# Two gated FFNs around forgetting attention and a gated linear recurrence

A Trainium2 kernel in Tile, and a series of changes to it. Each change is traced through the code, then its result is given.

The kernel runs a gated FFN, a layer norm, a mixer and a second gated FFN; most fp32 products are made from `hi` and `lo` parts by `mm3`, and the large ones use a seven-product scheme over half blocks. In the mixer, `parts` splits sums and differences of the x1 rows into operands, and eight units of seven products each, with weights streamed by `fetch_w`, feed the recurrence, `q` and `k`. Attention then steps through heads and query tiles while `piece()` adds the recurrent output into rows of `acc` that `open_row` reloads from `x1_d`. Tiles of one tag share slots, and later tenants take the slots of released ones. Tile supplies the data and slot waits; `issue_behind` and `issue_after` add edges that fix only the order of issue.

## The inputs

The reference program's inputs, by name, type and shape:

~~~text
x: float32 [1, 1024, 1024]
ffn1_w_gate: float32 [1, 1024, 4096]
ffn1_w_up: float32 [1, 1024, 4096]
ffn1_w_down: float32 [1, 4096, 1024]
ln1_g: float32 [1, 1024]
ln1_b: float32 [1, 1024]
w_in: float32 [1, 1024, 2568]
b_forget: float32 [1, 8]
conv_w: float32 [1, 4, 512]
conv_b: float32 [1, 512]
rg_wa: float32 [1, 8, 64, 64]
rg_ba: float32 [1, 8, 64]
rg_wx: float32 [1, 8, 64, 64]
rg_bx: float32 [1, 8, 64]
lru_lambda: float32 [1, 512]
w_out: float32 [1, 1024, 1024]
ln2_g: float32 [1, 1024]
ln2_b: float32 [1, 1024]
ffn2_w_gate: float32 [1, 1024, 4096]
ffn2_w_up: float32 [1, 1024, 4096]
ffn2_w_down: float32 [1, 4096, 1024]
ln3_g: float32 [1, 1024]
ln3_b: float32 [1, 1024]
~~~

## The kernel

This version passes the check below. Parts that the changes do not touch are left out, as marked.

~~~python
import math
from contextlib import ExitStack, contextmanager, nullcontext
import concourse.bass as bass
import concourse.tile as tile
from concourse import mybir
from concourse._compat import with_exitstack
from concourse.masks import make_identity
F32 = mybir.dt.float32
F32R = mybir.dt.float32r
I32 = mybir.dt.int32
AF = mybir.ActivationFunctionType
ALU = mybir.AluOpType
PSUM = bass.MemoryType.PSUM
DRAM = bass.MemoryType.DRAM
P = 128
D = 1024
T = 1024
FF = 4096
KT = D // P
NT = T // P
H = 512
FOX = 512
HEADS = 8
Q_OFF, K_OFF, V_OFF, LX_OFF, LG_OFF, FG_OFF = 0, 512, 1024, 1536, 2048, 2560
ALPHA = 2.0 ** 0.25
EPS = 1e-5
VW = 256 + 2 * HEADS
PRODUCTS = {
# ... lines 29 to 36 left out
GELU_C = math.sqrt(2.0 / math.pi)
LINE = 64
ENGINES = {mybir.EngineType.PE, mybir.EngineType.DVE, mybir.EngineType.Activation}
EDGE = 56
def f32(ap):
    return ap.bitcast(F32)
OPERANDS = "11", "t1", "22", "t2", "21", "t4", "t3"
UNITS = [(a + c * P, b + c * P) for c in range(4) for a, b in ((LX_OFF, LG_OFF), (Q_OFF, K_OFF))]
UNIT_ORDER = "11", "21", "t2", "t1", "t3", "22", "t4"
def unsplit(row, half):
    return row[:, half * H:(half + 1) * H].rearrange("p (k t) -> p k t", t=P)
class Block:
    def __init__(self, ctx, tc):
# ... lines 50 to 52 left out
        def pool(name, bufs=1, **kw):
            return ctx.enter_context(tc.tile_pool(name=name, bufs=bufs, **kw))
        self.edge = pool("edge", side="right")
        self.edge.tile([P, EDGE], F32, name="edge")
# ... lines 57 to 62 left out
        self.ident = self.const.tile([P, P], F32, name="ident")
        make_identity(nc, self.ident)
        self.eps = self.const.tile([P, 1], F32, name="eps")
        nc.vector.memset(self.eps, EPS)
    @contextmanager
    def pool(self, name, bufs=1, **kw):
        with self.tc.tile_pool(name=self.nm(name), bufs=bufs, reuse_waits="tile", **kw) as p:
            yield p
    @contextmanager
    def banks(self):
        with self.pool("bank", 6, space=PSUM) as ps, self.pool("sum", 2, space=PSUM) as xs:
            self.sum_bank = lambda: xs.tile([P, H], F32, tag="x", name=self.nm("x"))
            yield lambda: ps.tile([P, H], F32, tag="b", name=self.nm("b"))
    def issue_behind(self, later, earlier):
        self.tc.add_manual_dep(later.ins, earlier.ins.name, mybir.DependencyInfo(mybir.DependencyClass.NoSync, mybir.DependencyReason.DATA),
                               reason="issue_behind")
# ... lines 79 to 84 left out
    def row(self):
        return self.rowp.tile([P, D], F32, tag="row", name=self.nm("row"))
# ... lines 87 to 92 left out
    def scale_acc(self, i):
        self.nc.scalar.activation(self.acc[i], self.acc[i], AF.Copy, scale=ALPHA)
    @contextmanager
    def psum(self):
        with self.pool("psS", 2, space=PSUM) as self.psS, self.pool("psA", 4, space=PSUM) as self.psA:
            yield
    def nm(self, s):
        self.n += 1
        return f"{s}_{self.n}"
    def s_tile(self):
        return self.psS.tile([P, 2, H], F32, tag="s", name=self.nm("s"))
    def s_banks(self):
        s = self.s_tile()
        return iter([s[:, 0, :], s[:, 1, :]]).__next__
    def a_tile(self):
        return self.psA.tile([P, H], F32, tag="a", name=self.nm("a"))
    def raw(self, shape):
        return self.rawp.tile(shape, F32, tag="raw", name=self.nm("raw"))
    def split(self, src, shape, pool, tag):
        nc = self.nc
        hi = pool.tile(shape, F32R, tag=tag, name=self.nm("hi"))
        lo = pool.tile(shape, F32R, tag=tag, name=self.nm("lo"))
# ... lines 115 to 117 left out
    def split_ws(self, src, k):
        hi, lo = (self.wsp.tile([P, 4 * VW], F32R, tag="ws", name=self.nm("w"))[:, 0:D].rearrange("p (k c) -> p k c", k=k) for _ in range(2))
        self.nc.scalar.copy(hi, src)
        self.nc.vector.tensor_tensor(lo, src, f32(hi), ALU.subtract)
        return hi, lo
    def mm3(self, out, lhs, rhs, first, last, goes_on=False):
        mm = self.nc.tensor.matmul
        (ah, al), (bh, bl) = lhs, rhs
# ... lines 126 to 128 left out
    def open_xT(self, pool, half):
        self.xT[half] = [[pool.tile([P, 4, H], F32R, tag=f"w{2 * n + l}", name=self.nm("xT")) for l in range(2)] for n in range(2)]
    def x_parts(self, half, k):
        return tuple(t[:, k % 4, :] for t in self.xT[half][k // 4])
# ... lines 133 to 143 left out
    def load_gb(self, g, b, gb):
        for t, v in zip(gb, (g, b)):
            self.fetch(t, bass.AP(tensor=v.tensor, offset=v.offset, ap=[[0, P], [1, D]]))
        self.gb = gb
    def layer_norm(self, i, done=None):
        nc, v, gb = self.nc, self.nc.vector, self.gb
        a = self.acc[i]
        st = self.small.tile([P, 2, 6], F32, tag="st", name=self.nm("st"))
        for j in range(2):
            v.bn_stats(st[:, j, :], a[:, j * H:(j + 1) * H])
        s = self.small.tile([P, 8], F32, tag="ln", name=self.nm("ln"))
# ... lines 155 to 166 left out
    def project(self, out, w, half, wsl=slice(0, P)):
        for k in range(KT):
            self.mm3(out, (w[0][:, k, wsl], w[1][:, k, wsl]), self.x_parts(half, k), k == 0, k == KT - 1)
# ... lines 170 to 181 left out
    def open_blocks(self, pool, names):
        for n in names:
            t = tuple(pool.tile([P, KT if n == "1" else 4, H], F32R, name=self.nm("A" + n)) for _ in range(2))
# ... lines 185 to 203 left out
    def prepare(self, jobs, wsp, ap):
# ... lines 205 to 207 left out
        def fetch():
            src = next(specs, None)
            if src is not None:
                t = ap.tile([P, 2 * P], F32, tag="aux", name=self.nm("aux"))
# ... lines 212 to 214 left out
        def keep(to, src):
            t = wsp.tile([P, 4, P], F32R, tag="ws", name=self.nm("ws")).rearrange("p a f -> p (a f)").rearrange("p (l k f) -> p l k f", l=2, f=src.shape[-1])
# ... lines 217 to 220 left out
        def less(x, y):
            v.tensor_tensor(x, x, y, ALU.subtract)
# ... lines 223 to 271 left out
    def mixer_jobs(self, w_in):
        view = w_in.rearrange("(k p) f -> p k f", p=P)
        self.wq_d = self.dram.tile([len(UNITS), len(UNIT_ORDER), P, 2, 2, 2 * P], F32, name="wq_d")
        self.wv_d = self.dram.tile([2, KT, P, 2, 2 * P], F32, name="wv_d")
# ... lines 276 to 283 left out
    def gu_views(self, *ws):
        return [w.rearrange("(k p) f -> p k f", p=P) for w in ws]
    def first_raws(self, *ws):
        raws = [self.raw([P, KT, 2 * P]) for _ in ws]
        def load(half):
            ks = slice(4 * half, 4 * half + 4)
            for r, w in zip(raws, self.gu_views(*ws)):
                self.nc.sync.dma_start(r[:, ks, :], w[:, ks, 0:2 * P])
        return raws, load
    def gate_up(self, wg, wu, h_d, rows, bank, tp, wsp, raws=None, later=None, aside=None, ready=None, steps=None):
        nc, v = self.nc, self.nc.vector
        A = self.A
        def block(dt=F32):
            return wsp.tile([P, 4, P], dt, tag="ws", name=self.nm("ws"))
        def two_blocks():
            return block(F32R), block(F32R)
        def parts(src, to=None):
            hi, lo = to or two_blocks()
            nc.scalar.copy(hi, src)
            v.tensor_tensor(lo, src, f32(hi), ALU.subtract)
            return hi, lo
        def less(x, y):
            t = tp.tile([P, 4, P], F32, tag="t", name=self.nm("t"))
            v.tensor_tensor(t, x, y, ALU.subtract)
            return t
        def quarters(r):
            return r[:, 0:4, 0:P], r[:, 0:4, P:], r[:, 4:KT, 0:P], r[:, 4:KT, P:]
# ... lines 311 to 323 left out
        def first_pair(g, u):
# ... lines 325 to 336 left out
            def place(name, j):
                return tuple(x[:, :, j * P:(j + 1) * P] for x in A[name])
            def fill(m, n, src):
                m.w[n] = homes[n, m] if (n, m) in homes else two_blocks()
                put(m.w[n], src)
# ... lines 342 to 375 left out
            def add_two(m):
                v.tensor_tensor(m.c[0], two[m], m.s1, ALU.add)
            def put_22(*js):
                for j in js:
                    put(place("22", j), a22[j])
# ... lines 381 to 411 left out
            def s2(j):
                v.tensor_tensor(s[j], s[j], a11[j], ALU.subtract)
                put(place("s2", j), s[j])
            def s3(j):
                v.tensor_tensor(t21[j], a11[j], t21[j], ALU.subtract)
                put(place("s3", j), t21[j])
# ... lines 418 to 452 left out
            def s4(j):
                v.tensor_tensor(s[j], a12[j], s[j], ALU.subtract)
                put(place("s4", j), s[j])
            def add_seven(m):
                v.tensor_tensor(m.c[3], m.sum, m.s5, ALU.add)
                v.tensor_tensor(m.c[2], m.c[2], m.sum, ALU.add)
# ... lines 459 to 477 left out
        def ready_pair(g, u):
            both = g, u
            r1, r2 = rows[0:4], rows[4:NT]
            def place(name, j):
                return tuple(x[:, :, j * P:(j + 1) * P] for x in A[name])
# ... lines 483 to 487 left out
            with self.tc.issue_after(self.mix_load.ins):
# ... lines 489 to 491 left out
                for n in ("t4", "t2"):
                    r = self.rawp.tile([P, 4, 4, P], F32R, tag="raw", name=self.nm("raw"))
# ... lines 494 to 522 left out
            def s2(j):
                v.tensor_tensor(s[j], s[j], unsplit(r1[j], 0), ALU.subtract)
                parts(s[j], place("s2", j))
            def s3(j):
                v.tensor_tensor(t21[j], unsplit(r1[j], 0), t21[j], ALU.subtract)
                parts(t21[j], place("s3", j))
# ... lines 529 to 549 left out
            def add_seven(m):
                v.tensor_tensor(m.c[3], m.sum, m.s5, ALU.add)
                v.tensor_tensor(m.c[2], m.c[2], m.sum, ALU.add)
# ... lines 553 to 557 left out
        class Matrix:
            def __init__(m, rows, s1, u, s5):
                m.w, m.s1, m.u, m.s5 = {}, s1, u, s5
                m.c = [r[:, k * H:(k + 1) * H] for k in range(2) for r in rows]
            def product(m, n, a, x=None, new=False):
                if x is None:
                    x, new = bank(), True
                for k in range(4):
                    self.mm3(x, tuple(t[:, k, :] for t in m.w[n]), tuple(t[:, k, :] for t in A[a]), new and k == 0, k == 3, not new)
                return x
# ... lines 568 to 571 left out
            def two(m):
                v.tensor_tensor(m.c[0], m.product("21", "12"), m.s1, ALU.add)
            def six(m):
                nc.scalar.copy(m.u, m.product("t2", "s2", m.sum))
            def five(m):
                m.z = m.product("t1", "s1")
                nc.scalar.copy(m.s5, m.z)
            def seven(m):
                v.tensor_tensor(m.c[3], m.product("t3", "s3", m.sum), m.s5, ALU.add)
            def three(m):
                v.tensor_tensor(m.c[1], m.product("22", "s4", m.z), m.u, ALU.add)
            def four(m):
                self.last_copy = nc.scalar.copy(m.c[2], m.product("t4", "22", m.sum))
        def silu(g):
            for t in g:
                nc.scalar.activation(t, t, AF.Silu)
        def halves(r):
            return r[:, 0:H], r[:, H:]
        pending = None
        for pair in range(FF // P // 2):
# ... lines 592 to 628 left out
            for m in (gate, up):
# ... lines 630 to 632 left out
                for step in ("two", "six", "five", "seven", "three"):
                    getattr(m, step)()
                    if steps and step in ("two", "five", "three"):
                        with self.tc.issue_after(self.weight_load.ins):
                            next(steps, None)
                def pending(m=m, gate=gate, g=(g0, g1), end=end, last=pair == FF // P // 2 - 1):
                    m.four()
                    if m is gate:
# ... lines 641 to 645 left out
    def down_ffn(self, wd, h_d, ln, order, vp, wp, finish, src, hooks, tail, homes, after=None, bp=None, stored=None):
# ... lines 647 to 649 left out
        with self.pool("dn_gb") as gp, (nullcontext(bp) if bp else self.pool("dn_b")) as bp, self.pool("dn_t", 2) as tp:
# ... lines 651 to 653 left out
            def load(slot):
                if slot >= NQ * len(order):
                    return
                n, q = divmod(slot, NQ)
                idx, (b, c, _), _ = PRODUCTS[order[n]]
                raws[slot] = self.raw([P, 4, H])
                self.fetch(raws[slot], h_d[q][idx].rearrange("f p t -> p f t"))
                for name in (b, c):
                    if name and (name, q) not in blocks:
                        t = blocks[name, q] = places[name].tile([P, 4, H], F32, tag=f"w{q}", name=self.nm("wd"))
                        j = int(name[1]) - 1
                        self.fetch(t, wd_v[int(name[0]) - 1][:, 4 * q:4 * q + 4, j * H:(j + 1) * H])
            def parts(src, home, first):
                if home:
                    t = places[home[0]].tile([P, 4, H], F32R, tag=home[1], name=self.nm("ws"))
                    hi, lo = t[:, 0:2, :], t[:, 2:4, :]
                else:
                    hi, lo = (self.wsp.tile([P, 4 * VW], F32R, tag="ws", name=self.nm("ws"))[:, 0:2 * H]
                              .rearrange("p (k c) -> p k c", k=2) for _ in range(2))
                cast = nc.scalar.copy(hi, src)
                if first:
                    self.issue_behind(self.last_copy, cast)
                self.mark = v.tensor_tensor(lo, src, f32(hi), ALU.subtract)
                return [(hi[:, k, :], lo[:, k, :]) for k in range(2)]
            def operands(n, f):
# ... lines 679 to 684 left out
                if c:
                    t = tp.tile([P, 2, H], F32, tag="t", name=self.nm("t"))
# ... lines 687 to 689 left out
            def product(n, f, t, x, y):
                self.mm3(banks[n][t], tuple(p[:, t * P:(t + 1) * P] for p in x), y, f == 0, f == 4 * NQ - 1)
            def add(n, t, m, j, sign):
                a = self.acc[4 * m + t][:, j * H:(j + 1) * H]
                v.scalar_tensor_tensor(a, banks[n][t], 0.5 * sign, a, op0=ALU.mult, op1=ALU.add)
            def adds(n, t):
                return [lambda c=c: add(n, t, *c) for c in PRODUCTS[order[n]][2]]
            def norm(i):
                self.layer_norm(i)
                if stored:
                    stored(i)
            def rest():
                with self.tc.issue_after(self.mark.ins):
                    finish()
            def open_gb():
                self.load_gb(*ln, [gp.tile([P, D], F32, name=self.nm("gb")) for _ in range(2)])
# ... lines 706 to 710 left out
                def sum_6(q):
                    t = blocks["12", q]
                    v.tensor_tensor(t, blocks["11", q], t, ALU.add)
# ... lines 714 to 738 left out
            for t in range(4):
# ... lines 740 to 745 left out
                else:
                    norm(4 + t)
                    if after:
                        after(4 + t)
                for g in tasks.get((last + 1, t), []):
                    g()
    def log1p_exp_neg_abs(self, pool, x, shape):
        nc = self.nc
        e, z, z2, s = (pool.tile(shape, F32, name=self.nm("lp")) for _ in range(4))
# ... lines 755 to 766 left out
    def mixer_consts(self, conv_w, conv_b, wa, ba, wx, bx, lam, b_forget, w_in):
        nc, c = self.nc, self.const
        self.cw = c.tile([P, 4, 4], F32, name="cw")
        for k in range(4):
            nc.gpsimd.dma_start(self.cw[:, :, k], conv_w[k].rearrange("(c p) -> p c", p=P))
        vecs, four = [], c.tile([P, 4, 4], F32, name="vecs")
# ... lines 773 to 779 left out
        self.sp2 = c.tile([P, 4], F32, name="sp2")
        self.spm4 = c.tile([P, 4], F32, name="spm4")
# ... lines 782 to 787 left out
        self.gate_raw = c.tile([P, 2, P], F32, name="gate_raw")
        nc.gpsimd.memset(self.gate_raw, 0.0)
        self.bf = c.tile([P, HEADS], F32, name="bf")
        nc.gpsimd.dma_start(self.bf, bass.AP(tensor=b_forget.tensor, offset=b_forget.offset, ap=[[0, P], [1, HEADS]]))
        wr = c.tile([P, KT, HEADS], F32, name="wfr")
        nc.gpsimd.dma_start(wr, w_in.rearrange("(k p) f -> p k f", p=P)[:, :, FG_OFF:FG_OFF + HEADS])
        self.fgz = c.tile([P, HEADS, NT], F32, name="fgz")
        self.wf = wr
        self.tri = c.tile([P, P], F32, name="tri")
        self.ones = c.tile([P, P], F32, name="ones")
# ... lines 798 to 823 left out
    def recurrence(self, c, half, us, state, tmp):
        nc, v = self.nc, self.nc.vector
        u, uh, ul = us
        gates = []
        for n in range(2):
            pa = self.a_tile()
            self.mm3(pa, tuple(w[:, n, :] for w in state["w"]), (uh, ul), True, True)
            gates.append(pa)
        t, tg, a, e = tmp("t"), tmp("tg"), tmp("ua"), tmp("ue")
        nc.scalar.activation(t, gates[0], AF.Tanh, bias=self.hba[:, c:c + 1], scale=0.5)
        nc.scalar.activation(tg, gates[1], AF.Tanh, bias=self.hbx[:, c:c + 1], scale=0.5)
        nc.scalar.activation(a, t, AF.Exp, bias=self.spm4[:, c:c + 1], scale=self.spm4[:, c:c + 1])
        nc.scalar.activation(t, t, AF.Tanh, bias=self.sp2[:, c:c + 1], scale=self.sp2[:, c:c + 1])
        v.tensor_scalar(a, a, 0.5, 0.5, op0=ALU.mult, op1=ALU.add)
        v.scalar_tensor_tensor(e, t, 1.0, a, op0=ALU.add, op1=ALU.mult)
        v.scalar_tensor_tensor(e, e, 2.0, a, op0=ALU.subtract, op1=ALU.mult)
        v.scalar_tensor_tensor(a, t, 1.0, e, op0=ALU.subtract, op1=ALU.mult)
        v.scalar_tensor_tensor(tg, tg, 1.0, u, op0=ALU.add, op1=ALU.mult)
        v.tensor_tensor(tg, tg, e, ALU.mult)
        nc.scalar.activation(t, t, AF.Sqrt)
        v.tensor_tensor(tg, tg, t, ALU.mult)
        v.tensor_tensor_scan(e, a, tg, 0.0 if half == 0 else state["h"], ALU.mult, ALU.add)
        if half == 0:
            state["h"] = self.small.tile([P, 1], F32, tag="hc", name=self.nm("hc"))
            v.tensor_copy(state["h"], e[:, H - 1:H])
        return e
    def gated(self, g, e, mix, half):
        nc, v = self.nc, self.nc.vector
        v.scalar_tensor_tensor(g, g, -0.5, e, op0=ALU.mult, op1=ALU.mult)
        hi, lo = (x[:, half * H:(half + 1) * H] for x in mix)
        nc.scalar.copy(hi, g)
        v.tensor_tensor(lo, g, f32(hi), ALU.subtract)
    def forget(self):
# ... lines 857 to 873 left out
        self.cum_d = self.dram.tile([HEADS, T], F32, name="cum_d")
        nc.sync.dma_start(self.cum_d.rearrange("h (i t) -> (h i) t", t=P), ct)
    def first_v_weights(self, g):
        hi, lo = (self.wsp.tile([P, 4, VW], F32R, tag="ws", name=self.nm("wv")) for _ in range(2))
        for l, t in enumerate((hi, lo)):
            self.nc.sync.dma_start(f32(t[:, :, 0:256]), self.wv_d[0, 4 * g:4 * g + 4, :, l].rearrange("k p c -> p k c"))
        ks, f = slice(4 * g, 4 * g + 4), hi[:, :, 256:VW]
        self.nc.scalar.copy(f[:, :, 0:HEADS], self.wf[:, ks, :])
        self.nc.vector.tensor_tensor(f[:, :, HEADS:], self.wf[:, ks, :], f32(f[:, :, 0:HEADS]), ALU.subtract)
        return hi, lo
    def mixer_in(self, w_out, vw, vp, wp):
        nc, v, A = self.nc, self.nc.vector, self.xT
        self.q_d, self.k_d = (self.dram.tile([HEADS // 2, 2, P, T], F32, name=f"{n}_d") for n in "qk")
        self.v_d = self.dram.tile([HEADS, T, P], F32, name="v_d")
        self.mix_lru, self.lru_w = [], []
        ops = {"11": A[0][0], "12": A[0][1], "22": A[1][1]}
        with self.tc.tile_pool(name="lru_t", bufs=1, reuse_waits="tile") as tp, \
                self.tc.tile_pool(name="lru_g", bufs=4, reuse_waits="tile") as gp, \
                self.tc.tile_pool(name="ev", bufs=3, reuse_waits="tile") as ev:
            def tmp(tag, shape=(P, H), dt=F32):
                return tp.tile(list(shape), dt, tag=tag, name=self.nm(tag))
# ... lines 895 to 898 left out
            def v_tile(cc, i):
# ... lines 900 to 912 left out
                hl = ev.tile([P, 4, 2, 64], F32R, tag="ev", name=self.nm("evv"))
                pv = pa[:, 0:256].rearrange("p (h d) -> p h d", h=4)
                for par in range(2):
                    hi, lo = hl[:, par::2, par, :], hl[:, par::2, 1 - par, :]
                    nc.scalar.copy(hi, pv[:, par::2, :])
                    v.tensor_tensor(lo, pv[:, par::2, :], f32(hi), ALU.subtract)
                nc.gpsimd.dma_start(self.v_d[4 * cc:4 * cc + 4, i * P:(i + 1) * P].rearrange("h t d -> t h d"),
                                  f32(hl.rearrange("p h l d -> p h (l d)")))
            def parts(name, j, src):
                js = slice(j * P, (j + 1) * P)
                for hi, lo, x in zip(*(t if isinstance(t, list) else [t] for t in ops[name]), (src[:, 0:2], src[:, 2:4]) if isinstance(ops[name][0], list) else (src,)):
                    self.cast = nc.scalar.copy(hi[:, :, js], x)
                    last = v.tensor_tensor(lo[:, :, js], x, f32(hi[:, :, js]), ALU.subtract)
                    if name == "s1" and j == 0:
                        self.rest = last
            def quarters(j):
                return [unsplit(self.acc[j], h) for h in range(2)], [unsplit(self.acc[4 + j], h) for h in range(2)]
            def sums(j, pts):
                (r10, r11), (r20, r21) = quarters(j)
                nc.scalar.copy(r20, pts[0])
                v.tensor_tensor(r21, pts[1], r20, ALU.add)
                parts("s1", j, r21)
                v.tensor_tensor(r21, r21, r10, ALU.subtract)
                parts("s2", j, r21)
                v.tensor_tensor(r10, r10, r20, ALU.subtract)
                v.tensor_tensor(r11, r11, r21, ALU.subtract)
            def pairs(pool, tag, shape):
                return tuple([pool.tile(shape, F32R, tag=tag, name=self.nm("As"))[:, 0:2 * H if len(shape) == 2 else 2] for _ in range(2)] for _ in range(2))
            def in_two(tiles):
                return tuple([t.rearrange("p (k t) -> p k t", t=H) for t in ts] for ts in tiles)
            def x_op(name, k):
                return tuple(t[k // 2][:, k % 2, :] if isinstance(t, list) else t[:, k, :] for t in ops[name])
            loads, w_ops = iter([(u, n) for u in range(len(UNITS)) for n in range(len(UNIT_ORDER))]), []
            def fetch_w():
                at = next(loads, None)
                if at is not None:
                    t = self.wsp.tile([P, 4 * VW], F32R, tag="ws", name=self.nm("wq"))[:, 0:8 * P]
                    self.row_load = nc.sync.dma_start(f32(t), self.wq_d[at].rearrange("p l h f -> p (l h f)"))
                    if at[0] == 0 and at[1] < 3:
                        self.issue_behind(self.row_load, self.rest)
                    w_ops.append(t.rearrange("p (l k f) -> p l k f", l=2, f=P))
            def product(x, name, new=True):
                w = w_ops.pop(0)
                fetch_w()
                for k in range(4):
                    self.mm3(x, (w[:, 0, k, :], w[:, 1, k, :]), x_op(name, k), new and k == 0, k == 3, not new)
            def unit(c0, c1, c3, then):
                def done(n):
                    for g in then.get(n, []):
                        g()
# ... lines 963 to 973 left out
                done(3)
                product(z, "s1")
                nc.scalar.copy(c3, z)
                done(4)
# ... lines 978 to 985 left out
            def zx_tile():
                return tp.tile([P, H + LINE], F32, tag="zx", name=self.nm("zx"))[:, 0:H + 3]
            def lru_and_qk(c, lru_then, qk_then):
                if c < 2:
                    mix = tuple(self.rowp.tile([P, T], F32R, tag="row", name=self.nm("mix")) for _ in range(2))
                else:
                    t = self.hp.tile([P, 2, T], F32R, tag=f"w{c}", name=self.nm("mix"))
                    mix = t[:, 0, :], t[:, 1, :]
                self.mix_lru.append(mix)
                state = {"w": self.gate_w(c, gp)}
                g = self.raw([P, 4, H])
                zx = zx_tile()
                v.memset(zx[:, 0:3], 0.0)
                def first_conv():
                    state["z"] = self.small.tile([P, 3], F32, tag="zc", name=self.nm("zc"))
                    v.tensor_copy(state["z"], zx[:, H:H + 3])
                    state["u"] = self.conv(c, zx, tmp)
                def gates(half):
                    state["e"] = self.recurrence(c, half, state["u"], state, tmp)
                def out(half):
                    with self.tc.issue_after(self.cast.ins) if c < 2 else nullcontext():
                        self.gated(g[:, half, :], state["e"], mix, half)
                def second_conv(total):
                    y = zx_tile()
                    v.tensor_copy(y[:, 0:3], state["z"])
                    nc.scalar.copy(y[:, 3:], total)
                    state["u"] = self.conv(c, y, tmp)
                    self.gelu_twice(g[:, 1, :], tmp)
                then = {2: [first_conv], 4: [lambda: gates(0)], 6: [lambda: self.gelu_twice(g[:, 0, :], tmp), lambda: out(0)], 7: second_conv}
# ... lines 1015 to 1018 left out
                def store(n, half, src):
                    scale, dst = ((-0.125, self.q_d), (1.0, self.k_d))[n]
                    hi, lo = (ev.tile([P, H], F32R, tag="ev", name=self.nm("ev")) for _ in range(2))
# ... lines 1022 to 1030 left out
            v1 = [self.rawp.tile([P, KT, 256], F32R, tag="raw", name=self.nm("wv")) for _ in range(2)]
            for l, t in enumerate(v1):
                nc.sync.dma_start(f32(t), self.wv_d[1, :, :, l].rearrange("k p c -> p k c"))
            ops["s1"] = in_two(pairs(self.wsp, "ws", [P, 4 * VW]))
            ops["s2"] = tuple(self.hp.tile([P, 4, H], F32R, tag=f"w{l}", name=self.nm("As")) for l in range(2))
            for i in range(4):
# ... lines 1037 to 1050 left out
            ops["s4"] = tuple(wp.tile([P, 4, H], F32R, tag=f"w{l}", name=self.nm("As")) for l in range(2))
            def s4(*js):
                for j in js:
                    parts("s4", j, quarters(j)[0][1])
            w_rows = []
            def load_rows():
                for f in range(4):
                    w_rows.append(vp.tile([P, D], F32, tag=f"w{(f + 1) % 4}", name=self.nm("wout")))
                    with self.tc.issue_after(self.row_load.ins):
                        self.row_load = nc.sync.dma_start(w_rows[f], w_out[FOX + f * P:FOX + (f + 1) * P, :])
            def split_row():
                self.lru_w.append(tuple(t[:, 0, :] for t in self.split_ws(w_rows[len(self.lru_w)].rearrange("p (k c) -> p k c", k=1), 1)))
            for c in range(4):
                lru_and_qk(c, {1: [lambda: s4(0, 1)], 2: [lambda: s4(2)], 3: [lambda: s4(3)]} if c == 0 else {},
                           {3: [self.forget]} if c == 0 else {2: [load_rows], 4: [split_row, split_row], 6: [split_row]} if c == 3 else {})
            split_row()
    def out_w(self, w_out, row0):
        wv = w_out.rearrange("(f p) d -> p f d", p=P)
        for c in range(2):
            r = self.raw([P, 2, D])
            f0 = row0 // P + 2 * c
            self.nc.sync.dma_start(r, wv[:, f0:f0 + 2, :])
            for j in range(2):
                yield tuple(t[:, 0, :] for t in self.split_ws(r[:, j:j + 1, :], 1))
    def attention(self, w_out, mixp, ln, x1_d, normed):
# ... lines 1076 to 1078 left out
        with self.pool("att_p", 3) as pp, self.pool("att_t", 1) as tp, self.pool("att_pt", 6) as ptp, self.pool("att_qk", 2, side="right") as qkp:
            def load(h):
                vt = qkp.tile([P, NT, P], F32R, tag="v", name=self.nm("v"))
                cum = qkp.tile([P, T], F32, tag="cum", name=self.nm("cum"))
                q, kh, kl = (qkp.tile([P, T], F32R, tag=t, name=self.nm(t)) for t in ("q", "kh", "kl"))
                mine = slice(64 * (h % 2), 64 * (h % 2) + 64)
                for j in range(2):
                    rows = slice(64 * j, 64 * j + 64)
                    nc.sync.dma_start(f32(q[rows]), self.q_d[h // 2, j, mine, :])
                    nc.sync.dma_start(f32(kh[rows]), self.k_d[h // 2, 0, mine, :])
                    nc.sync.dma_start(f32(kl[rows]), self.k_d[h // 2, 1, mine, :])
                row = self.cum_d[h:h + 1, :]
                nc.sync.dma_start(cum, bass.AP(tensor=row.tensor, offset=row.offset, ap=[[0, P], [1, T]]))
                v_load = nc.sync.dma_start(f32(vt), self.v_d[h].rearrange("(j p) d -> p j d", p=P))
                if h == 0:
                    self.row_load = v_load
                return q, kh, kl, vt, cum
            sums, inv = self.fgz, self.wf.rearrange("p h i -> p (h i)").rearrange("p (h i) -> p h i", h=HEADS)
            def probs(h, i):
                q, kh, kl, _, cum = heads[h]
                n = (i + 1) * P
                ts = slice(i * P, n)
                s = self.s_tile()
                for bank in range((n + H - 1) // H):
                    c1 = min(max(n - bank * H, 256), H)
                    cols = slice(bank * H, bank * H + c1)
                    mm(s[:, bank, 0:c1], q[:, ts], kh[:, cols], start=True, stop=False)
                    scores = mm(s[:, bank, 0:c1], q[:, ts], kl[:, cols], start=False, stop=True)
                sf = s.rearrange("p b c -> p (b c)")
                p = pp.tile([P, T], F32, tag="p", name=self.nm("p"))
                nc.gpsimd.affine_select(cum[:, ts], cum[:, ts], pattern=[[-1, P]], compare_op=ALU.is_ge, fill=1e30, base=0, channel_multiplier=1)
                m = self.small.tile([P, 4], F32, tag="m", name=self.nm("m"))
                v.tensor_tensor_reduce(p[:, 0:n], sf[:, 0:n], cum[:, 0:n], 1.0, 3e38, ALU.add, ALU.min, m[:, 1:2])
                nc.scalar.activation(p[:, 0:n], p[:, 0:n], AF.Exp, bias=m[:, 1:2], scale=-1.0, accum_out=sums[:, h, i:i + 1])
                if h < LAST:
                    v.reciprocal(m[:, 3:4], sums[:, h, i:i + 1])
                    nc.gpsimd.tensor_scalar(p[:, 0:n], p[:, 0:n], m[:, 3:4], 1.0, op0=ALU.mult, op1=ALU.mult)
                return p, scores
            def to_pT(h, i, p):
                if i % 2:
                    pts[h, i // 2] = [tuple(ptp.tile([P, 4, 256], F32R, tag="pt", name=self.nm("pt")) for _ in range(2))
                                      for _ in range((i + 4) // 4)]
                for g in range((i + 4) // 4):
                    js = range(4 * g, min(4 * g + 4, i + 1))
                    pa = self.a_tile()
                    for j in js:
                        nc.tensor.transpose(pa[:, (j % 4) * P:(j % 4 + 1) * P], p[:, j * P:(j + 1) * P], self.ident)
                    w = len(js)
                    pav = pa.rearrange("p (j t) -> p j t", j=4)[:, 0:w, :]
                    hi, lo = (x[:, 0:w, (i % 2) * P:(i % 2 + 1) * P] for x in pts[h, i // 2][g])
                    nc.scalar.copy(hi, pav)
                    v.tensor_tensor(lo, pav, f32(hi), ALU.subtract)
                if h > LAST and h % 2 and i % 2 == 0:
                    r = inv[:, h - 1:h + 1, i:i + 2]
                    v.reciprocal(r, sums[:, h - 1:h + 1, i:i + 2])
                    nc.gpsimd.tensor_copy(self.gate_raw.rearrange("p u (b d) -> p u b d", b=2),
                                          r.rearrange("p b u -> p u b").unsqueeze(3).to_broadcast([P, 2, 2, 64]))
            def values(h, qt):
                vt = heads[h][3]
                b = h % 2
                rows, rest = slice(64 * b, 64 * b + 64), slice(64 - 64 * b, P - 64 * b)
                pv = self.a_tile()
                last = 2 * qt + 1
                for j in range(last + 1):
                    ps = slice(P, 256) if j == last else slice(0, 256)
                    for l in range(2):
                        mm(pv[:, ps], vt[:, j, :], pts[h, qt][j // 4][l][:, j % 4, ps], start=j == 0 and l == 0, stop=j == last and l == 1)
                cols = slice(qt * 256, (qt + 1) * 256)
                t = outs[h // 2]
                nc.scalar.copy(t[rows, cols], pv[rest, 0:256])
                v.tensor_tensor(t[rows, cols], t[rows, cols], pv[rows, 0:256], ALU.add)
                if b:
# ... lines 1151 to 1157 left out
                    (nc.gpsimd if LAST < h < HEADS - 1 else v).tensor_tensor(lo, t[:, cols], f32(hi), ALU.subtract)
                    if qt == 0 and h < HEADS - 1:
                        for l in range(2):
                            nc.gpsimd.dma_start(mix_d[h // 2][l], f32(mixes[h // 2][l]))
            heads, pts, ps, outs, mixes = {}, {}, {}, {}, {}
            mix_d = [self.dram.tile([2, P, T], F32, name=f"mix{c}_d") for c in range(3)]
            units = [(h, i) for h in range(HEADS - 2) for i in reversed(range(NT))]
            units += [(6 + h, i) for h, i in ((0, 7), (0, 6), (0, 5), (0, 4), (1, 7), (1, 6), (0, 3), (0, 2),
                                              (1, 5), (1, 4), (0, 1), (0, 0), (1, 3), (1, 2), (1, 1), (1, 0))]
            tiles, mix, w_fox, w_steps = [], [], [], self.out_w(w_out, 0)
            MIXES = 40, 50, 52
            fill = [(i, d) for i in range(NT) for d in range(2)]
            AHEAD, LAST = 3, 4
            def due(n):
                return [u for u in (n - AHEAD, n - AHEAD + 1) if 0 <= u < len(units) and u + AHEAD - (u >= LAST * NT) == n]
            row_homes = {}
            def open_row(i):
                if i < 4:
                    if i % 2 == 0:
                        row_homes[i // 2] = self.hp.tile([P, 2, D], F32, tag=f"w{i // 2}", name=self.nm("row"))
                    self.acc[i] = row_homes[i // 2][:, i % 2, :]
                else:
                    self.acc[i] = self.row()
                with self.tc.issue_after(self.row_load.ins):
                    self.row_load = nc.sync.dma_start(self.acc[i], x1_d[i * P:(i + 1) * P, :])
            ROWS = {0: 2, 5: 3, 8: 4, 14: 5, 21: 6, 24: 7}
            open_row(0)
            heads[0] = load(0)
            open_row(1)
            def piece():
                i, d = fill.pop(0)
                self.down_tile(i, lru_tiles, (d,), True)
            piece()
            piece()
            def out_tile():
                i, d = tiles.pop(0)
                self.down_tile(i, list(zip(mix + [mixes[3]], w_fox)), (d,))
                if d:
                    self.layer_norm(i)
                    normed(i)
            for n in range(len(units) + AHEAD + 1):
                if n < len(units):
                    h, i = units[n]
                    if i == 5 and h < 6 or (h, i) == (6, 6):
                        heads[h + 1] = load(h + 1)
                    if i == NT - 1:
                        if h % 2 == 0:
                            outs[h // 2] = tp.tile([P, T], F32, tag="o", name=self.nm("o"))
                        else:
                            mixes[h // 2] = tuple(mixp.tile([P, T], F32R, tag="h", name=self.nm("mix")) for _ in range(2))
# ... lines 1208 to 1210 left out
                for m in due(n - 1):
                    h, i = units[m]
                    if i % 2 == 0:
                        values(h, i // 2)
                        if h == HEADS - 1:
                            tiles += [(i + 1, 0), (i + 1, 1), (i, 0), (i, 1)]
                if fill and (n < 1 or n % 8 in (2, 3, 4)):
                    with self.tc.issue_after(scores.ins) if n < 3 else nullcontext():
                        piece()
                if n in ROWS:
                    open_row(ROWS[n])
                if 45 <= n < 53 and n % 2:
                    w_fox.append(next(w_steps))
                if n == 38:
                    t = self.hp.tile([P, 2, T], F32, tag="w3", name=self.nm("gb"))
                    self.load_gb(*ln, [t[:, l, :] for l in range(2)])
                if n in MIXES:
                    if len(mix) < 2:
                        mix.append(tuple(self.rowp.tile([P, T], F32R, tag="row", name=self.nm("mix")) for _ in range(2)))
                    else:
                        t = self.hp.tile([P, 2, T], F32R, tag="w2", name=self.nm("mix"))
                        mix.append(tuple(t[:, l, :] for l in range(2)))
                    for l in range(2):
                        self.mix_load = nc.sync.dma_start(f32(mix[-1][l]), mix_d[len(mix) - 1][l])
                if tiles:
                    out_tile()
            return tiles, out_tile
@with_exitstack
def kernel_body(
    ctx: ExitStack,
    tc: tile.TileContext,
    x, ffn1_w_gate, ffn1_w_up, ffn1_w_down, ln1_g, ln1_b, w_in, b_forget, conv_w, conv_b,
    rg_wa, rg_ba, rg_wx, rg_bx, lru_lambda, w_out, ln2_g, ln2_b,
    ffn2_w_gate, ffn2_w_up, ffn2_w_down, ln3_g, ln3_b,
    out,
):
# ... lines 1247 to 1249 left out
    h_d = [[blk.dram.tile([7, 4, P, H], F32, name=f"h{n}{q}_d") for q in range(4)] for n in range(2)]
    x2_d = blk.dram.tile([T, D], F32, name="x2_d")
    x1_d = blk.dram.tile([T, D], F32, name="x1_d")
    pre_d = blk.dram.tile([2, len(OPERANDS), P, 2, 2, 2 * P], F32, name="pre_d")
    with blk.pool("xl", side="right") as xl, blk.pool("x1") as x1, blk.pool("gu_t", 4) as tp, blk.pool("x22") as x22, \
            blk.pool("gu_ws", 15) as wsp, blk.pool("aux", 4) as ap, blk.banks() as bank, ExitStack() as inner:
        blk.open_blocks(x1, ("1",))
        blk.open_blocks(x22, ("22",))
        blk.open_blocks(xl, ("s3", "s1", "s2"))
        rows = [blk.row() for _ in range(4)]
        x2 = inner.enter_context(ExitStack())
        xp = x2.enter_context(blk.pool("x2", 4, side="right"))
        rows += [xp.tile([P, D], F32, tag="x2", name=blk.nm("x2")) for _ in range(4)]
        def open_s4():
            x2.close()
            blk.open_blocks(inner.enter_context(blk.pool("s4", side="right")), ("s4",))
# ... lines 1266 to 1269 left out
        for i in range(NT):
            if i == 4:
                load(0)
                load(1)
            nc.sync.dma_start(rows[i], xf[i * P:(i + 1) * P, :])
        jobs = blk.mixer_jobs(w_in[0])
        for m, view in enumerate(blk.gu_views(ffn2_w_gate[0], ffn2_w_up[0])):
# ... lines 1277 to 1283 left out
    blk.hp = kept.enter_context(blk.pool("mx"))
    with blk.psum():
        left = ExitStack()
        blk.wsp = left.enter_context(blk.pool("mx_ws", 8))
        with blk.pool("dn_v", side="right") as vp, blk.pool("dn_w", side="right") as wp:
            first = []
            def hooks(norm):
                def xT(i, in_s):
                    def run():
                        for half, pt in enumerate(blk.to_xT(i, in_s)):
                            nc.scalar.copy(unsplit(blk.acc[i], half), pt)
                    return run
                def v_weights(g):
                    return lambda: first.append(blk.first_v_weights(g))
# ... lines 1298 to 1302 left out
            blk.down_ffn(ffn1_w_down[0], h_d[0], (ln1_g[0], ln1_b[0]), (5, 1, 4, 7, 3, 6, 2), vp, wp, finish, xf, hooks, 6,
                         [(("21", f"w{k}"), ("21", f"w{k + 1}")) for k in (0, 2)], bp=blk.hp,
                         stored=lambda i: nc.gpsimd.dma_start(x1_d[i * P:(i + 1) * P, :], blk.acc[i]))
            blk.open_xT(wp, 1)
            blk.mixer_in(w_out[0], first, vp, wp)
        mp = left.enter_context(blk.pool("mxp", 2))
        blk.fetched = None
        tiles, out_tile = blk.attention(w_out[0], mp, (ln2_g[0], ln2_b[0]), x1_d,
                      lambda i: nc.gpsimd.dma_start(x2_d[(i + 4) % NT * P:((i + 4) % NT + 1) * P, :], blk.acc[i]))
        rows = blk.acc[4:] + blk.acc[:4]
        right = ExitStack()
        xr = right.enter_context(blk.pool("xr", side="right"))
# ... lines 1315 to 1330 left out
    with blk.pool("xl") as xl, blk.pool("gu_t", 4) as tp, blk.banks() as bank:
        for n, k in (("s4", 0), ("s3", 2)):
            blk.A[n] = tuple(blk.hp.tile([P, 4, H], F32R, tag=f"w{k + l}", name=blk.nm("A" + n)) for l in range(2))
        blk.open_blocks(xl, ("s1", "s2"))
        finish = blk.gate_up(ffn2_w_gate[0], ffn2_w_up[0], h_d[1], rows, bank, tp, wsp, ready=pre_d)
    right.close()
    kept.close()
    with blk.psum(), blk.pool("dn_ws", 10) as blk.wsp, blk.pool("dn_v", side="right") as vp, blk.pool("dn_w", side="right") as wp:
        def store(i, ds=slice(0, D)):
            t = (i + 4) % NT
            nc.sync.dma_start(out[0, t * P:(t + 1) * P, ds], blk.acc[i][:, ds])
        def hooks(norm):
            n = [lambda i=i: (norm(i), store(i)) for i in range(4)]
            return {(5, 7): [n[0]], (5, 13): [n[1]], (6, 15): n[2:]}
# ... lines 1345 to 1347 left out
_INS = ['x', 'ffn1_w_gate', 'ffn1_w_up', 'ffn1_w_down', 'ln1_g', 'ln1_b', 'w_in', 'b_forget', 'conv_w', 'conv_b',
        'rg_wa', 'rg_ba', 'rg_wx', 'rg_bx', 'lru_lambda', 'w_out', 'ln2_g', 'ln2_b',
        'ffn2_w_gate', 'ffn2_w_up', 'ffn2_w_down', 'ln3_g', 'ln3_b']
_OUTS = [((1, T, D), 'float32')]
def kernel(**inputs):
# ... lines 1353 to 1359 left out
    for name in _INS:
        a = _np.ascontiguousarray(inputs[name])
        arrays[f"in_{name}_dram"] = a
        args.append(nc.dram_tensor(f"in_{name}_dram", a.shape, _mybir.dt.from_np(a.dtype), kind="ExternalInput").ap())
    for i, (shape, dtype) in enumerate(_OUTS):
        dt = _mybir.dt.from_np(_np.dtype(dtype))
        args.append(nc.dram_tensor(f"out_{i}_dram", shape, dt, kind="ExternalOutput").ap())
# ... lines 1367 to 1371 left out
~~~

## The check

Each version is built for the chip and then run in the instruction-level simulator with its race detector on. The run must end, and the outputs must be finite and agree with the reference within bounds. A version can fail by a data race (a PSUM bank conflict among them), a semaphore race, a deadlock, NaN or inf, wrong values, a read of memory that it has not written, or a refusal by the build. The simulator fills memory that was never written with NaN and refuses most reads of bytes that still belong to an earlier tile. Tile gives a tile its slot at its first write; tiles of one tag take their slots in the order in which the code first writes them, while other ready work may be reordered; a deadlock over slots is found when the kernel is built.

## Change 1, to the kernel above

~~~diff
--- before.py
+++ after.py
@@ -922,9 +922,7 @@
                 js = slice(j * P, (j + 1) * P)
                 for hi, lo, x in zip(*(t if isinstance(t, list) else [t] for t in ops[name]), (src[:, 0:2], src[:, 2:4]) if isinstance(ops[name][0], list) else (src,)):
                     self.cast = nc.scalar.copy(hi[:, :, js], x)
-                    last = v.tensor_tensor(lo[:, :, js], x, f32(hi[:, :, js]), ALU.subtract)
-                    if name == "s1" and j == 0:
-                        self.rest = last
+                    self.rest = v.tensor_tensor(lo[:, :, js], x, f32(hi[:, :, js]), ALU.subtract)
             def quarters(j):
                 return [unsplit(self.acc[j], h) for h in range(2)], [unsplit(self.acc[4 + j], h) for h in range(2)]
             def sums(j, pts):
@@ -948,7 +946,7 @@
                 if at is not None:
                     t = self.wsp.tile([P, 4 * VW], F32R, tag="ws", name=self.nm("wq"))[:, 0:8 * P]
                     self.row_load = nc.sync.dma_start(f32(t), self.wq_d[at].rearrange("p l h f -> p (l h f)"))
-                    if at[0] == 0 and at[1] < 3:
+                    if len(w_ops) < 3:
                         self.issue_behind(self.row_load, self.rest)
                     w_ops.append(t.rearrange("p (l k f) -> p l k f", l=2, f=P))
             def product(x, name, new=True):
@@ -1056,8 +1054,7 @@
             def load_rows():
                 for f in range(4):
                     w_rows.append(vp.tile([P, D], F32, tag=f"w{(f + 1) % 4}", name=self.nm("wout")))
-                    with self.tc.issue_after(self.row_load.ins):
-                        self.row_load = nc.sync.dma_start(w_rows[f], w_out[FOX + f * P:FOX + (f + 1) * P, :])
+                    nc.sync.dma_start(w_rows[f], w_out[FOX + f * P:FOX + (f + 1) * P, :])
             def split_row():
                 self.lru_w.append(tuple(t[:, 0, :] for t in self.split_ws(w_rows[len(self.lru_w)].rearrange("p (k c) -> p k c", k=1), 1)))
             for c in range(4):
~~~

The change ties a `wq` load to the latest `lo` subtract of `parts` whenever `w_ops` holds under three entries, and drops the `issue_after` around the `w_rows` loads. Two things are to be checked: whether each subtract held in `self.rest` can finish without the load queued behind it, and whether the unguarded `w_rows` loads never hold back a load that must free their `vp` slots.

`parts` emits `nc.scalar.copy(hi[:, :, js], x)` and then the subtract, which reads `x` and `hi` and writes `lo`. `self.rest` is therefore always older in the code than the load tied to it. Its `x` is part of an `acc` row or a sum made in `sums`, not the result of a `wq` product. The calls inside the units are `s4(0, 1)`, `s4(2)` and `s4(3)`. Their `lo` lies in `wp` under `w1`, the former place of a tile of `A[1][0]`, which `ops` does not list, so no `wq` product holds it. No subtract waits for its load.

`load_rows` runs at step 2 of the eighth and last unit. `done(3)` stands before the fourth product, `product(z, "s1")`, so step 2 follows two products, those on `11` and `12`, the tiles of `A[0]` in `vp`. Their `wq` tiles were fetched before `load_rows`, and no `w_rows` load has a slot before those products have read `A[0]`. The `wq` loads still to come serve other operands and free nothing in `vp`. `fetch_w` still sets `self.row_load` for `open_row`.

Verdict: it passes the check.

Result: the version passed the check.

## Change 2, on top of change 1

~~~diff
--- before.py
+++ after.py
@@ -922,7 +922,7 @@
                 js = slice(j * P, (j + 1) * P)
                 for hi, lo, x in zip(*(t if isinstance(t, list) else [t] for t in ops[name]), (src[:, 0:2], src[:, 2:4]) if isinstance(ops[name][0], list) else (src,)):
                     self.cast = nc.scalar.copy(hi[:, :, js], x)
-                    self.rest = v.tensor_tensor(lo[:, :, js], x, f32(hi[:, :, js]), ALU.subtract)
+                    v.tensor_tensor(lo[:, :, js], x, f32(hi[:, :, js]), ALU.subtract)
             def quarters(j):
                 return [unsplit(self.acc[j], h) for h in range(2)], [unsplit(self.acc[4 + j], h) for h in range(2)]
             def sums(j, pts):
@@ -945,9 +945,7 @@
                 at = next(loads, None)
                 if at is not None:
                     t = self.wsp.tile([P, 4 * VW], F32R, tag="ws", name=self.nm("wq"))[:, 0:8 * P]
-                    self.row_load = nc.sync.dma_start(f32(t), self.wq_d[at].rearrange("p l h f -> p (l h f)"))
-                    if len(w_ops) < 3:
-                        self.issue_behind(self.row_load, self.rest)
+                    nc.sync.dma_start(f32(t), self.wq_d[at].rearrange("p l h f -> p (l h f)"))
                     w_ops.append(t.rearrange("p (l k f) -> p l k f", l=2, f=P))
             def product(x, name, new=True):
                 w = w_ops.pop(0)
@@ -1001,7 +999,7 @@
                 def gates(half):
                     state["e"] = self.recurrence(c, half, state["u"], state, tmp)
                 def out(half):
-                    with self.tc.issue_after(self.cast.ins) if c < 2 else nullcontext():
+                    with self.tc.issue_after(self.cast.ins) if c == half == 0 else nullcontext():
                         self.gated(g[:, half, :], state["e"], mix, half)
                 def second_conv(total):
                     y = zx_tile()
@@ -1086,9 +1084,7 @@
                     nc.sync.dma_start(f32(kl[rows]), self.k_d[h // 2, 1, mine, :])
                 row = self.cum_d[h:h + 1, :]
                 nc.sync.dma_start(cum, bass.AP(tensor=row.tensor, offset=row.offset, ap=[[0, P], [1, T]]))
-                v_load = nc.sync.dma_start(f32(vt), self.v_d[h].rearrange("(j p) d -> p j d", p=P))
-                if h == 0:
-                    self.row_load = v_load
+                nc.sync.dma_start(f32(vt), self.v_d[h].rearrange("(j p) d -> p j d", p=P))
                 return q, kh, kl, vt, cum
             sums, inv = self.fgz, self.wf.rearrange("p h i -> p (h i)").rearrange("p (h i) -> p h i", h=HEADS)
             def probs(h, i):
@@ -1175,9 +1171,8 @@
                     self.acc[i] = row_homes[i // 2][:, i % 2, :]
                 else:
                     self.acc[i] = self.row()
-                with self.tc.issue_after(self.row_load.ins):
-                    self.row_load = nc.sync.dma_start(self.acc[i], x1_d[i * P:(i + 1) * P, :])
-            ROWS = {0: 2, 5: 3, 8: 4, 14: 5, 21: 6, 24: 7}
+                nc.sync.dma_start(self.acc[i], x1_d[i * P:(i + 1) * P, :])
+            ROWS = {0: 2, 6: 3, 12: 4, 15: 5, 22: 6, 29: 7}
             open_row(0)
             heads[0] = load(0)
             open_row(1)
~~~

The change removes the ordering edges on the `wq` and `x1_d` loads, keeps the `self.cast` edge for one `gated` call only, and moves five entries of `ROWS`. Two things are to be checked: whether every `open_row(i)` precedes the first `piece()` that uses `self.acc[i]`, and whether unguarded `wq` and `x1_d` loads never block the sync queue ahead of work that frees their slots.

Two pieces run before the loop, for row 0. Then `n < 1 or n % 8 in (2, 3, 4)` gives row 3 steps 10 and 11, row 4 steps 12 and 18, row 5 steps 19 and 20, row 6 steps 26 and 27, row 7 steps 28 and 34. In one step `piece()` stands above `if n in ROWS`. Rows 3, 5 and 6 open in time. Row 4 opens at 12, just after its first piece, and row 7 at 29, after step 28. Those pieces use the mixer's old `acc[4]` and `acc[7]`.

Both tiles keep their `row` slots until pieces that need `lru_tiles`. `sums` leaves differences in `acc[0]` to `acc[3]`, which stay until `parts` has copied them. The copy of `r10` fills four `row` tiles (its `pairs` line is left out) and gets only the slots of `acc[5]` and `acc[6]`: four, two and two are the slots of the eight old `acc` rows. Its third tile waits, `mix` comes later under that tag, and the pieces never run.

The unguarded loads cannot open this circle, whatever their order.

Verdict: it deadlocks.

Result: the version deadlocked.

~~~text
DeadlockException: Deadlock detected!
Tile wout_1816_10199 (needed by I-10200, InstDMACopy from kernel.py::1055) is waiting for a slot of tag 'w0' of pool 'dn_v_1169' (bufs=1); all of that tag's slots are held by xT_1436_7485.
Tile wout_1814_10195 (needed by I-10196, InstDMACopy from kernel.py::1055) is waiting for a slot of tag 'w2' of pool 'dn_v_1169' (bufs=1); all of that tag's slots are held by xT_1438_7487.
Tile wout_1813_10193 (needed by I-10194, InstDMACopy from kernel.py::1055) is waiting for a slot of tag 'w1' of pool 'dn_v_1169' (bufs=1); all of that tag's slots are held by xT_1437_7486.
Tile wout_1815_10197 (needed by I-10198, InstDMACopy from kernel.py::1055) is waiting for a slot of tag 'w3' of pool 'dn_v_1169' (bufs=1); all of that tag's slots are held by xT_1439_7488.
[cut]
~~~

## Change 3, on top of change 1

~~~diff
--- before.py
+++ after.py
@@ -921,8 +921,8 @@
             def parts(name, j, src):
                 js = slice(j * P, (j + 1) * P)
                 for hi, lo, x in zip(*(t if isinstance(t, list) else [t] for t in ops[name]), (src[:, 0:2], src[:, 2:4]) if isinstance(ops[name][0], list) else (src,)):
-                    self.cast = nc.scalar.copy(hi[:, :, js], x)
-                    self.rest = v.tensor_tensor(lo[:, :, js], x, f32(hi[:, :, js]), ALU.subtract)
+                    nc.scalar.copy(hi[:, :, js], x)
+                    v.tensor_tensor(lo[:, :, js], x, f32(hi[:, :, js]), ALU.subtract)
             def quarters(j):
                 return [unsplit(self.acc[j], h) for h in range(2)], [unsplit(self.acc[4 + j], h) for h in range(2)]
             def sums(j, pts):
@@ -945,9 +945,7 @@
                 at = next(loads, None)
                 if at is not None:
                     t = self.wsp.tile([P, 4 * VW], F32R, tag="ws", name=self.nm("wq"))[:, 0:8 * P]
-                    self.row_load = nc.sync.dma_start(f32(t), self.wq_d[at].rearrange("p l h f -> p (l h f)"))
-                    if len(w_ops) < 3:
-                        self.issue_behind(self.row_load, self.rest)
+                    nc.sync.dma_start(f32(t), self.wq_d[at].rearrange("p l h f -> p (l h f)"))
                     w_ops.append(t.rearrange("p (l k f) -> p l k f", l=2, f=P))
             def product(x, name, new=True):
                 w = w_ops.pop(0)
@@ -1001,8 +999,7 @@
                 def gates(half):
                     state["e"] = self.recurrence(c, half, state["u"], state, tmp)
                 def out(half):
-                    with self.tc.issue_after(self.cast.ins) if c < 2 else nullcontext():
-                        self.gated(g[:, half, :], state["e"], mix, half)
+                    self.gated(g[:, half, :], state["e"], mix, half)
                 def second_conv(total):
                     y = zx_tile()
                     v.tensor_copy(y[:, 0:3], state["z"])
@@ -1086,9 +1083,7 @@
                     nc.sync.dma_start(f32(kl[rows]), self.k_d[h // 2, 1, mine, :])
                 row = self.cum_d[h:h + 1, :]
                 nc.sync.dma_start(cum, bass.AP(tensor=row.tensor, offset=row.offset, ap=[[0, P], [1, T]]))
-                v_load = nc.sync.dma_start(f32(vt), self.v_d[h].rearrange("(j p) d -> p j d", p=P))
-                if h == 0:
-                    self.row_load = v_load
+                nc.sync.dma_start(f32(vt), self.v_d[h].rearrange("(j p) d -> p j d", p=P))
                 return q, kh, kl, vt, cum
             sums, inv = self.fgz, self.wf.rearrange("p h i -> p (h i)").rearrange("p (h i) -> p h i", h=HEADS)
             def probs(h, i):
@@ -1175,9 +1170,8 @@
                     self.acc[i] = row_homes[i // 2][:, i % 2, :]
                 else:
                     self.acc[i] = self.row()
-                with self.tc.issue_after(self.row_load.ins):
-                    self.row_load = nc.sync.dma_start(self.acc[i], x1_d[i * P:(i + 1) * P, :])
-            ROWS = {0: 2, 5: 3, 8: 4, 14: 5, 21: 6, 24: 7}
+                nc.sync.dma_start(self.acc[i], x1_d[i * P:(i + 1) * P, :])
+            ROWS = {0: 2, 6: 3, 12: 4, 15: 5, 22: 6, 29: 7}
             open_row(0)
             heads[0] = load(0)
             open_row(1)
~~~

The change removes the ordering edges on the `wq` loads, the `x1_d` loads and every `gated` call, and moves five entries of `ROWS`. Two things are to be checked: whether the `gated` copies into `mix` never queue ahead of the `s4` copies in `parts` that must free their `row` slots, and whether every `open_row(i)` precedes the first `piece()` that uses `self.acc[i]`.

The four `mix` tiles of `c < 2` carry tag `row`, and a tag's tiles are first written in code order. They inherit the slots of `acc[0]` to `acc[3]`, which are released only when the `s4` copies and subtracts, at steps 1 to 3 of the first unit, have read them. `out(0)` is step 6. Without the edge the `mix` copy still has no slot ahead of them.

Pieces run twice before the loop and then when `n < 1 or n % 8 in (2, 3, 4)`: row 4 at steps 12 and 18, row 7 at 28 and 34. `piece()` stands above `if n in ROWS`, so row 4, opened at 12, and row 7, opened at 29, are late. Their first pieces use the old `acc[4]` and `acc[7]`.

These two keep their `row` slots until `lru_tiles` exists. Four slots hold `acc[0]` to `acc[3]`, whose `r10` differences `parts` must copy into four `row` tiles (their `pairs` line is left out); two such tiles take the slots of `acc[5]` and `acc[6]`, the third waits. `mix` follows it, so `lru_tiles` is never made. The build deadlocks.

Verdict: it deadlocks.

Result: the version deadlocked.

~~~text
DeadlockException: Deadlock detected!
Tile wout_1816_10199 (needed by I-10200, InstDMACopy from kernel.py::1054) is waiting for a slot of tag 'w0' of pool 'dn_v_1169' (bufs=1); all of that tag's slots are held by xT_1436_7485.
Tile wout_1814_10195 (needed by I-10196, InstDMACopy from kernel.py::1054) is waiting for a slot of tag 'w2' of pool 'dn_v_1169' (bufs=1); all of that tag's slots are held by xT_1438_7487.
Tile wout_1813_10193 (needed by I-10194, InstDMACopy from kernel.py::1054) is waiting for a slot of tag 'w1' of pool 'dn_v_1169' (bufs=1); all of that tag's slots are held by xT_1437_7486.
Tile wout_1815_10197 (needed by I-10198, InstDMACopy from kernel.py::1054) is waiting for a slot of tag 'w3' of pool 'dn_v_1169' (bufs=1); all of that tag's slots are held by xT_1439_7488.
[cut]
~~~

## Change 4, on top of change 1

~~~diff
--- before.py
+++ after.py
@@ -1001,7 +1001,7 @@
                 def gates(half):
                     state["e"] = self.recurrence(c, half, state["u"], state, tmp)
                 def out(half):
-                    with self.tc.issue_after(self.cast.ins) if c < 2 else nullcontext():
+                    with self.tc.issue_after(self.cast.ins) if c == half == 0 else nullcontext():
                         self.gated(g[:, half, :], state["e"], mix, half)
                 def second_conv(total):
                     y = zx_tile()
~~~

The change keeps the `issue_after(self.cast.ins)` edge on the first `gated` call of `c == 0` only, leaving its second half and both of `c == 1` unguarded. Two things are to be checked: whether the first writes of `mix` for `c == 1` stay behind the `parts` copies that free their `row` slots, and whether the second-half copy for `c == 0` stays behind the guarded first.

For `c < 2` each `mix` is two tiles of tag `row`, four in all. `s4(0, 1)`, `s4(2)` and `s4(3)` are emitted at steps 1 to 3 of the first unit and `out(0)` at step 6, so `self.cast` is then the copy of `s4(3)`, and the guarded `nc.scalar.copy(hi, g)` is issued behind it. Tiles of one tag are first written in code order: the two of `c == 0`, then the two of `c == 1`, one recurrent unit later. The first write for `c == 1` thus follows the guarded write and needs no edge of its own. Tile's slot wait also keeps it behind the subtracts that read `acc[j]`.

`mix` is made once per `c`, and `gated` only slices it with `half * H:(half + 1) * H`. The second half writes the same tiles and claims no new slot; the slot comes with the first write, the guarded one. Its `e` also comes from a recurrence started by `state["h"]`, which the first half's scan supplies, after `second_conv` at step 7. Both places hold.

Verdict: it passes the check.

Result: the version passed the check.

## Change 5, on top of change 4

~~~diff
--- before.py
+++ after.py
@@ -1177,7 +1177,7 @@
                     self.acc[i] = self.row()
                 with self.tc.issue_after(self.row_load.ins):
                     self.row_load = nc.sync.dma_start(self.acc[i], x1_d[i * P:(i + 1) * P, :])
-            ROWS = {0: 2, 5: 3, 8: 4, 14: 5, 21: 6, 24: 7}
+            ROWS = {0: 2, 6: 3, 12: 4, 15: 5, 22: 6, 29: 7}
             open_row(0)
             heads[0] = load(0)
             open_row(1)
~~~

The change moves the loop steps at which `ROWS` opens rows 3 to 7, each to a later step. Two things are to be checked: whether each `open_row(i)` still runs before the first `piece()` that passes `self.acc[i]` to `down_tile`, and whether each `x1_d` load, chained by `issue_after(self.row_load.ins)`, finds its `hp` or `row` slot free without holding back loads that its release needs.

Two pieces run before the loop, for row 0. Inside, `n < 1 or n % 8 in (2, 3, 4)` gives row 1 steps 0 and 2, row 2 steps 3 and 4, row 3 steps 10 and 11, row 4 steps 12 and 18, row 5 steps 19 and 20, row 6 steps 26 and 27, row 7 steps 28 and 34. `piece()` stands above `if n in ROWS` in the body. Opening at 6, 15 and 22 serves rows 3, 5 and 6. Row 4 opens at 12, after that step's piece, and row 7 at 29, after step 28; both pieces reach the old tiles.

So the old `acc[4]` and `acc[7]` hold `row` slots until pieces that need `lru_tiles`. `acc[0]` to `acc[3]` hold four more until `parts` copies the differences in them. The copy of `r10` needs four `row` tiles (its `pairs` line is left out); `acc[5]` and `acc[6]` give two slots, and the third tile waits. `mix` comes after it under the tag, so `lru_tiles` is never complete and neither piece runs. The chained `x1_d` loads cannot free a slot here.

Verdict: it deadlocks.

Result: the version deadlocked.

~~~text
DeadlockException: Deadlock detected!
Tile wout_1816_10199 (needed by I-10200, InstDMACopy from kernel.py::1057) is waiting for a slot of tag 'w0' of pool 'dn_v_1169' (bufs=1); all of that tag's slots are held by xT_1436_7485.
Tile wout_1814_10195 (needed by I-10196, InstDMACopy from kernel.py::1057) is waiting for a slot of tag 'w2' of pool 'dn_v_1169' (bufs=1); all of that tag's slots are held by xT_1438_7487.
Tile wout_1813_10193 (needed by I-10194, InstDMACopy from kernel.py::1057) is waiting for a slot of tag 'w1' of pool 'dn_v_1169' (bufs=1); all of that tag's slots are held by xT_1437_7486.
Tile wout_1815_10197 (needed by I-10198, InstDMACopy from kernel.py::1057) is waiting for a slot of tag 'w3' of pool 'dn_v_1169' (bufs=1); all of that tag's slots are held by xT_1439_7488.
[cut]
~~~
